# A change to a kernel

A Trainium2 kernel in Tile for eight cores. Each change is traced through the code before it is run; then its result is given, and at the end why.

## The inputs

From the reference program:

~~~python
D_MODEL = 1024
BATCH = 1
SEQ = 1024
DEPTH = 1
GRID_W = 64
CTX_LEN = 256
RET_HEADS = 4
RET_DK = D_MODEL // RET_HEADS
RET_DV = 2 * RET_DK
RET_CHUNK = 128
DIFF_DH = 64
DIFF_HEADS = D_MODEL // (2 * DIFF_DH)
DIFF_BLOCK = 128
D_FF = ((8 * D_MODEL // 3 + 127) // 128) * 128
CONV_W = 3
ROPE_BASE = 10000.0
LN_EPS = 1e-5
RET_Q = RET_HEADS * RET_DK
RET_V = RET_HEADS * RET_DV
DIFF_QK = DIFF_HEADS * 2 * DIFF_DH
DIFF_V = DIFF_HEADS * 2 * DIFF_DH
IN_SIZES = (RET_Q, RET_Q, RET_V, RET_V, DIFF_QK, DIFF_QK, DIFF_V, D_MODEL, D_MODEL)
N_IN = 2 * RET_Q + 2 * RET_V + 2 * DIFF_QK + DIFF_V + 2 * D_MODEL
kernel_name = 'hybrid_retention_diffattn_dit_layer'
_drawn_inputs = setup_float32
def setup_float32(seed: int = 0) -> dict:
    key = jax.random.key(0)
    ks = jax.random.split(key, 24)
    L, D = DEPTH, D_MODEL
    beta = (8.0 * DEPTH) ** -0.25
    def nrm(k, shape, scale):
        return scale * jax.random.normal(k, shape, jnp.float32)
    gamma0 = 1.0 - 2.0 ** (-5.0 - np.arange(RET_HEADS, dtype=np.float32))
    logit0 = jnp.asarray(np.log(gamma0 / (1.0 - gamma0)), jnp.float32)
    return {
        'x': nrm(ks[0], (BATCH, SEQ, D), 1.0),
        'c': nrm(ks[1], (BATCH, D), 1.0),
        'ctx': nrm(ks[2], (BATCH, CTX_LEN, D), 1.0),
        'c_ctx': nrm(ks[3], (D,), 1.0),
        'ln_in_g': 1.0 + nrm(ks[4], (D,), 0.02),
        'ln_in_b': nrm(ks[5], (D,), 0.02),
        'w_mod': nrm(ks[6], (L, D, 6 * D), 0.5 * D ** -0.5),
        'b_mod': nrm(ks[7], (L, 6 * D), 0.02),
        'w_in': nrm(ks[8], (L, D, N_IN), D ** -0.5),
        'b_gate': nrm(ks[9], (L, 2 * D), 0.02),
        'ret_decay_logit': logit0 + nrm(ks[10], (L, 2, RET_HEADS), 0.1),
        'diff_lambda': nrm(ks[11], (L, 4, DIFF_DH), 0.1),
        'diff_subln_g': 1.0 + nrm(ks[12], (L, 2 * DIFF_DH), 0.02),
        'w_ret_out': nrm(ks[13], (L, RET_V, D), RET_V ** -0.5),
        'w_diff_out': nrm(ks[14], (L, DIFF_V, D), DIFF_V ** -0.5),
        'w_o': nrm(ks[15], (L, D, D), beta * D ** -0.5),
        'ln1_g': 1.0 + nrm(ks[16], (L, D), 0.02),
        'ln1_b': nrm(ks[17], (L, D), 0.02),
        'w_up': nrm(ks[18], (L, D, 2 * D_FF), D ** -0.5),
        'conv_w': nrm(ks[19], (L, CONV_W, D_FF), CONV_W ** -0.5),
        'conv_b': nrm(ks[20], (L, D_FF), 0.02),
        'w_down': nrm(ks[21], (L, D_FF, D), beta * D_FF ** -0.5),
        'ln2_g': 1.0 + nrm(ks[22], (L, D), 0.02),
        'ln2_b': nrm(ks[23], (L, D), 0.02),
    }
def setup_float32(seed=0):
    import zlib
    import numpy as np
    out = dict(_drawn_inputs(seed))
    spreads = {}
    factors = {'ctx': 4.415,
     'c_ctx': 3.025,
     'ln_in_g': 2.85,
     'b_mod': 4.496,
     'b_gate': 49.618,
     'ret_decay_logit': 26.12,
     'diff_lambda': 8.0,
     'diff_subln_g': 64.0,
     'ln1_g': 7.673,
     'ln1_b': 7.745,
     'conv_b': 24.853,
     'ln2_g': 7.934,
     'ln2_b': 8.21,
     'ln_in_b': 5.235}
    for name, (base, spread) in spreads.items():
        noise = np.random.default_rng([zlib.crc32(name.encode()), seed]).standard_normal(out[name].shape)
        drawn = base * np.exp(spread * noise) if base else spread * noise
        out[name] = jnp.asarray(drawn.astype(out[name].dtype))
    for name, factor in factors.items():
        out[name] = (out[name] * factor).astype(out[name].dtype)
    return out
def setup_inputs():
    return {k: jnp.asarray(v).astype(jnp.bfloat16) for k, v in setup_float32(0).items()}
~~~

## The kernel

This version passes the check below. Parts that the changes do not touch are left out, as marked.

~~~python
import numpy as np
import ml_dtypes
from contextlib import ExitStack
import concourse.bass as bass
from concourse import mybir
BF = mybir.dt.bfloat16
F32 = mybir.dt.float32
F32R = mybir.dt.float32r
F16 = mybir.dt.float16
AF = mybir.ActivationFunctionType
OP = mybir.AluOpType
AX = mybir.AxisListType.X
EPS = 1e-5
ALPHA = 2.0 ** 0.25
GROUP = [list(range(8))]
OFF_QR, OFF_KR, OFF_VR, OFF_GR = 0, 1024, 2048, 4096
OFF_QD, OFF_KD, OFF_VD, OFF_GATE = 6144, 7168, 8192, 9216
NFF = 22
NW = 8
NW2 = 8
C_COSR, C_SINR = 0, 1024
C_WV = 2048
C_QF, C_QB = 2052, 2308
C_DP, C_DN = 2564, 3076
C_END = 3588
def input_shard_spec():
    m = ("core_a", "core_b", "hbm")
    return {"x": (None, m, None), "ctx": (None, m, None)}
def _axial(head_dim):
    half = head_dim // 2
    inv = (10000.0 ** (-(np.arange(0, half, 2, dtype=np.float32) / half))).astype(np.float32)
    row = np.repeat(np.arange(16, dtype=np.float32), 64)
    col = np.tile(np.arange(64, dtype=np.float32), 16)
    return np.concatenate([row[:, None] * inv, col[:, None] * inv], axis=-1)
def _table_r():
    t = np.zeros((128, C_END), np.float32)
    ar = _axial(256).T
    t[:, C_COSR:C_COSR + 1024] = np.cos(ar)
    t[:, C_SINR:C_SINR + 1024] = np.sin(ar)
    p = np.arange(128)
    q = np.arange(256)
    t[:, C_QF:C_QF + 256] = q + 1
    t[:, C_QB:C_QB + 256] = 256 - q
    for r in range(2):
        t[:, C_WV + r] = 255 - (r * 128 + p)
        t[:, C_WV + 2 + r] = r * 128 + p
        d = q[None, :] - (r * 128 + p)[:, None]
        t[:, C_DP + r * 256:C_DP + (r + 1) * 256] = np.maximum(d, 0)
        t[:, C_DN + r * 256:C_DN + (r + 1) * 256] = np.maximum(-d, 0)
    return t.astype(ml_dtypes.bfloat16)
def _table_d():
    ad = np.tile(_axial(64).T, (4, 1))
    return np.concatenate([np.cos(ad), np.sin(ad)], axis=1).astype(np.float16)
def _table_i():
    t = np.zeros((128, 256), np.float32)
    t[:, 0:128] = np.eye(128)
    for p in range(128):
        if p % 64 < 32:
            t[p + 32, 128 + p] = -1.0
        else:
            t[p - 32, 128 + p] = 1.0
    return t
def kernel(tc, ins, outs):
    nc = tc.nc
    out = outs[0]
    V, S, G, T, SP = nc.vector, nc.scalar, nc.gpsimd, nc.tensor, nc.sync
    pid = nc.partition_id()
    hd = pid // 2
    x, ctx = ins["x"][0], ins["ctx"][0]
    w_in = ins["w_in"][0].rearrange("(k p) n -> p k n", p=128)
    w_mod = ins["w_mod"][0].rearrange("(k p) n -> p k n", p=128)
    w_up = ins["w_up"][0].rearrange("(k p) n -> p k n", p=128)
    w_down = ins["w_down"][0].rearrange("(k p) n -> p k n", p=128)
    w_ret = ins["w_ret_out"][0].rearrange("(k p) n -> p k n", p=128)
    w_dif = ins["w_diff_out"][0].rearrange("(k p) n -> p k n", p=128)
    w_o = ins["w_o"][0].rearrange("(k p) n -> p k n", p=128)
    tab_i = nc.inline_tensor(_table_i(), name="tabi")
    tab_d = nc.inline_tensor(_table_d(), name="tabd")
    tab_r = nc.inline_tensor(_table_r(), name="tabr")
    with ExitStack() as es:
        cp = es.enter_context(tc.sbuf_pool(name="const", bufs=1))
        wp = es.enter_context(tc.sbuf_pool(name="wring", bufs=NW))
        pp = es.enter_context(tc.psum_pool(name="ps", bufs=1))
        def B(name, dt=F32):
            return pp.tile([128, 512 if dt == F32 else 1024], dt, name=name, tag="B", bufs=8)
        def W(name, dt=BF):
            return wp.tile([128, 4096 if dt in (BF, F16) else 2048], dt, name=name, tag="W")
        def const(shape, dt, name):
            return cp.tile(shape, dt, name=name)
        def kv(ap, k=8):
            return ap.rearrange("p (k n) -> p k n", k=k)
        def rows(ap):
            return ap.rearrange("(n f) -> n f", f=128)
        def sync(a, b):
            tc.add_manual_dep(a.ins, b.ins.name, mybir.DependencyInfo(mybir.DependencyClass.Sync, mybir.DependencyReason.DATA), reason="pace")
        def after(a, b):
            tc.add_manual_dep(a.ins, b.ins.name, mybir.DependencyInfo(mybir.DependencyClass.NoSync, mybir.DependencyReason.DATA), reason="order")
        chain, gate = [], []
        def ld(o_, i_, depth=2):
            d = SP.dma_start(out=o_, in_=i_)
            if len(chain) >= depth:
                sync(d, chain[-depth])
            elif gate:
                sync(d, gate[0])
            chain.append(d)
            return d
        sEarly = ExitStack()
        ep = sEarly.enter_context(tc.sbuf_pool(name="early", bufs=1))
        ap_ = sEarly.enter_context(tc.sbuf_pool(name="attn", bufs=1))
        tp = sEarly.enter_context(tc.sbuf_pool(name="tmp", bufs=2))
        def at(shape, dt, name):
            return ap_.tile(shape, dt, name=name)
        def et(shape, dt, name):
            return ep.tile(shape, dt, name=name)
        xo = W("xo")
        xown, cown = xo[:, 0:1024], xo[0:32, 1024:2048]
        SP.dma_start(out=xown, in_=x)
        SP.dma_start(out=cown, in_=ctx)
        identf = ep.tile([128, 256], F32, name="identf", tag="pt", bufs=10)
        SP.dma_start(out=identf[:], in_=tab_i[:, :])
        vecA = const([16, 128], BF, "vecA")
        S.dma_start(out=vecA[0:8, :], in_=rows(ins["c"][0]))
        S.dma_start(out=vecA[8:16, :], in_=rows(ins["c_ctx"][:]))
        lg = const([128, 2], BF, "lg")
        S.dma_start(out=lg[:], in_=ins["ret_decay_logit"][0][:, bass.ds(hd, 1)].rearrange("a b -> b a").partition_broadcast(128).rearrange("p b a -> p (b a)"))
        wm1 = kv(xo[:, 2048:4096])
        SP.dma_start(out=wm1, in_=w_mod[:, :, bass.ds(pid * 256, 256)])
        wqk = W("wqk", F16)
        wqkd = kv(wqk[:, 0:2048].bitcast(BF))
        SP.dma_start(out=wqkd[:, :, 128:256], in_=w_in[:, :, bass.ds(pid * 128 + OFF_KD, 128)])
        SP.dma_start(out=wqkd[:, :, 0:128], in_=w_in[:, :, bass.ds(pid * 128 + OFF_QD, 128)])
        vec1 = const([80, 128], BF, "vec1")
        pos1, r = {}, 0
        for nm, ap, n in [("lig", ins["ln_in_g"][:], 8),
                          ("lib", ins["ln_in_b"][:], 8), ("bmod", ins["b_mod"][0], 48),
                          ("l1g", ins["ln1_g"][0], 8), ("l1b", ins["ln1_b"][0], 8)]:
            SP.dma_start(out=vec1[r:r + n, :], in_=rows(ap))
            pos1[nm] = (r, r + n)
            r += n
        tabd = wqk[:, 2048:4096]
        ident = const([128, 128], BF, "ident")
        ident16 = const([128, 128], F16, "ident16")
        rotf = const([128, 128], F32R, "rotf")
        mod1 = const([128, 4], F32, "mod1")
        mod1r = const([128, 8, 4], F32, "mod1r")
        mod2 = const([128, 4], F32, "mod2")
        mod2r = const([128, 8, 4], F32, "mod2r")
        xT16 = const([128, 8, 128], F16, "xT16")
        cT16 = const([128, 8, 32], F16, "cT16")
        HK = [(0, 3), (3, 6), (6, 8)]
        hxt = []
        for i, (a, b) in enumerate(HK):
            w = W("hx%d" % i, F16)
            hxt.append(w[:, 0:8 * (b - a) * 128].rearrange("p (r f) -> p r f", r=8))
        hct = w[:, 2048:4096].rearrange("p (r f) -> p r f", r=8)
        mhalf = const([128, 4], F32, "mhalf")
        G.memset(mhalf[:], -0.5)
        def rsqrt(dst, src, n, scale=None, np_=128):
            tmp = const([128, n], F32, "rs_" + dst.name)
            if scale is None:
                V.tensor_scalar(out=tmp[0:np_, :], in0=src, scalar1=EPS, scalar2=None, op0=OP.add)
            else:
                V.tensor_scalar(out=tmp[0:np_, :], in0=src, scalar1=scale, scalar2=EPS, op0=OP.mult, op1=OP.add)
            return G.tensor_tensor(out=dst[0:np_, :], in0=tmp[0:np_, :], in1=mhalf[0:np_, 0:n], op=OP.pow)
        mv = const([128, 2, 2], F32, "mv")
        xrow = const([128, 1024], F16, "xrow")
        crow = ep.tile([32, 1024], F16, name="crow", tag="pt", bufs=10)
        def ln_stats(a, src, np_):
            st = const([128, 2, 6], F32, "st%d" % a)
            bn = [V.bn_stats(st[0:np_, i, :], src[:, i * 512:(i + 1) * 512]) for i in range(2)]
            aggr = V.bn_aggr(mv[0:np_, a, :], st[0:np_].rearrange("p a b -> p (a b)"))
            rs = const([128, 1], F32, "rs0_%d" % a)
            return bn, aggr, rsqrt(rs, mv[0:np_, a, 1:2], 1, np_=np_), rs
        _, aggr, powx, rsx = ln_stats(0, xown, 128)
        after(V.tensor_copy(ident16[:], identf[:, 0:128]), aggr)
        idc = V.tensor_copy(ident[:], identf[:, 0:128])
        after(idc, aggr)
        xri = V.tensor_scalar(out=xrow[:], in0=xown, scalar1=mv[:, 0, 0:1], scalar2=rsx[:], op0=OP.subtract, op1=OP.mult)
        identr = const([128, 128], F32R, "identr")
        S.copy(identr[:], identf[:, 0:128])
        S.copy(rotf[:], identf[:, 128:256])
        colA = const([128, 16], F32, "colA")
        ps = B("colps", BF)
        colT = T.transpose(ps[:, 0:16], vecA[:], ident[0:16, 0:16])
        V.tensor_copy(colA[:], ps[:, 0:16])
        cth = const([128, 16], F32, "cth")
        S.activation(cth[:], colA[:], AF.Tanh, scale=0.5)
        ch = const([128, 16], F32, "ch")
        V.tensor_scalar(out=ch[:], in0=colA[:], scalar1=0.5, scalar2=None, op0=OP.mult)
        condf = const([128, 16], F32, "condf")
        condi = V.scalar_tensor_tensor(out=condf[:], in0=cth[:], scalar=1.0, in1=ch[:], op0=OP.add, op1=OP.mult)
        after(condi, xri)
        cond = const([128, 8, 4], BF, "cond")
        V.tensor_copy(cond[:, :, 0:2].rearrange("p k s -> p s k"), condf[:].rearrange("p (s k) -> p s k", s=2))
        V.tensor_tensor(out=cond[:, :, 2:4].rearrange("p k s -> p s k"), in0=condf[:].rearrange("p (s k) -> p s k", s=2),
                        in1=cond[:, :, 0:2].rearrange("p k s -> p s k"), op=OP.subtract)
        for i, (a, b) in enumerate(HK):
            ps = B("psx%d" % i, F16)
# ... lines 199 to 208 left out
        for b in range(2):
            for k in range(8):
                m1i = T.matmul(ps[:, b * 4:b * 4 + 4], wm1[:, k, b * 128:(b + 1) * 128], cond[:, k, :], start=(k == 0), stop=(k == 7))
                after(m1i, xt)
        V.tensor_reduce(mod1[:].rearrange("p (b s) -> p b s", b=2), ps[:, 0:8].rearrange("p (b h s) -> p b s h", b=2, h=2), axis=AX, op=OP.add)
        bn, _, _, rsc = ln_stats(1, cown, 32)
        for x_ in bn:
            after(x_, xcp)
        V.tensor_scalar(out=crow[:], in0=cown, scalar1=mv[0:32, 1, 0:1], scalar2=rsc[0:32, :], op0=OP.subtract, op1=OP.mult)
# ... lines 218 to 229 left out
        V.tensor_scalar(out=la[:], in0=lgf[:], scalar1=-1.0, scalar2=None, op0=OP.mult)
        V.tensor_tensor(out=lb_[:], in0=lgf[:], in1=la[:], op=OP.min)
        after(S.activation(le[:], lb_[:], AF.Exp), xca)
        S.activation(ll[:], le[:], AF.Ln, bias=1.0)
        V.tensor_scalar(out=lm[:], in0=lgf[:], scalar1=0.0, scalar2=None, op0=OP.min)
        V.tensor_tensor(out=ld_[:], in0=lm[:], in1=ll[:], op=OP.subtract)
# ... lines 236 to 239 left out
        def c1(nm):
            return col1[:, pos1[nm][0]:pos1[nm][1]]
        hT = at([128, 8, 1024], BF, "hT")
        hcT = at([128, 8, 256], BF, "hcT")
# ... lines 244 to 246 left out
        GB = const([128, 2, 2, 8], F32, "GB")
        mdone = []
        cc0 = tc.collective(replica_groups=GROUP, shared_outs=[mod1r[:], hct] + hxt, sems=5)
        with cc0 as cc:
            incs = []
            for i, (a, b) in enumerate(HK):
                incs.append(cc.remote_dma_broadcast_einops(hxt[i], xT16[:, a:b, :].rearrange("p k t -> p (k t)"), remote_sem=cc.sems[i], repeat="R p f -> S p R f"))
                if i == 0:
                    incm = cc.remote_dma_broadcast_einops(mod1r[:], mod1[:], remote_sem=cc.sems[3], repeat="R p f -> S p R f")
            incc = cc.remote_dma_broadcast_einops(hct, cT16[:].rearrange("p k t -> p (k t)"), remote_sem=cc.sems[4], repeat="R p f -> S p R f")
            cc.wait_inc(cc.sems[3], incm, acquire=[mod1r[:]])
            m1 = mod1r[:].rearrange("p r (b s) -> p s (r b)", s=2)
            for s in range(2):
                sc = const([128, 8], F32, "sc%d" % s)
                V.scalar_tensor_tensor(out=sc[:], in0=m1[:, s, 8:16], scalar=1.0, in1=bm[:, 8:16], op0=OP.add, op1=OP.add)
                V.tensor_tensor(out=GB[:, s, 0, :], in0=c1("lig"), in1=sc[:], op=OP.mult)
                tb = const([128, 8], F32, "tb%d" % s)
                V.tensor_tensor(out=tb[:], in0=c1("lib"), in1=sc[:], op=OP.mult)
                tb2 = const([128, 8], F32, "tbb%d" % s)
                V.tensor_tensor(out=tb2[:], in0=m1[:, s, 0:8], in1=bm[:, 0:8], op=OP.add)
                V.tensor_tensor(out=GB[:, s, 1, :], in0=tb[:], in1=tb2[:], op=OP.add)
            for i, (a, b) in enumerate(HK):
                cc.wait_inc(cc.sems[i], incs[i], acquire=[hxt[i]])
                hv = hxt[i].rearrange("p r (k t) -> p r k t", t=128)
                for k in range(a, b):
                    mdone.append(V.tensor_scalar(out=hT[:, k, :].rearrange("p (r t) -> p r t", r=8), in0=hv[:, :, k - a, :], scalar1=GB[:, 0, 0, k:k + 1], scalar2=GB[:, 0, 1, k:k + 1], op0=OP.mult, op1=OP.add))
            cc.wait_inc(cc.sems[4], incc, acquire=[hct])
            hv = hct.rearrange("p r (k t) -> p r k t", t=32)
            for k in range(8):
# ... lines 276 to 278 left out
        for k in range(8):
            hownl = G.tensor_scalar(out=hown[:, k, :], in0=xT16[:, k, :], scalar1=GB[:, 0, 0, k:k + 1], scalar2=GB[:, 0, 1, k:k + 1], op0=OP.mult, op1=OP.add)
        wgt_ = W("wgr")
        wgv, tabc = kv(wgt_[:, 0:2048]), wgt_[:, 2048:4096]
        wv = W("wv")
        wvv = kv(wv[:, 0:3072])
        ld(tabd, tab_d[:, :])
        ld(wvv[:, :, 0:128], w_in[:, :, bass.ds(pid * 128 + OFF_VD, 128)])
        ld(wvv[:, :, 128:384], w_in[:, :, bass.ds(pid * 256 + OFF_VR, 256)])
        ld(wgv, w_in[:, :, bass.ds(pid * 256 + OFF_GR, 256)])
        vec2 = const([105, 128], BF, "vec2")
        pos2, r = {}, 0
        for nm, ap, n in [("bg", ins["b_gate"][0], 16), ("cb", ins["conv_b"][0], 22),
                          ("cw0", ins["conv_w"][0][0], 22), ("cw1", ins["conv_w"][0][1], 22),
                          ("cw2", ins["conv_w"][0][2], 22), ("sub", ins["diff_subln_g"][0], 1)]:
            SP.dma_start(out=vec2[r:r + n, :], in_=rows(ap))
            pos2[nm] = (r, r + n)
            r += n
        dl = const([128, 4, 64], BF, "dl")
        SP.dma_start(out=dl[:], in_=ins["diff_lambda"][0].partition_broadcast(128))
        wr = W("wr")
        wrv = kv(wr[:])
# ... lines 301 to 303 left out
        tabr = ep.tile([128, 1024], BF, name="tabr", tag="pt", bufs=10)
        tabm = ep.tile([128, 1024], BF, name="tabm", tag="pt", bufs=10)
        SP.dma_start(out=tabr[:, 0:516], in_=tab_r[:, C_WV:C_DP])
        SP.dma_start(out=tabm[:], in_=tab_r[:, C_DP:C_END])
        wgate = []
        for i in range(3):
# ... lines 310 to 313 left out
        wm2v = kv(wm2[:])
        ld(wm2v, w_mod[:, :, bass.ds(pid * 512 + 2048, 512)])
        w = W("wgate3")
        ld(kv(w[:]), w_in[:, :, OFF_GATE + 3 * 512:OFF_GATE + 4 * 512])
        wgate.append(kv(w[:]))
        def hx(k, h):
            return hT[:, k, h * 512:(h + 1) * 512]
        def hc(k):
            return hcT[:, k, :]
        def htok(k, tt):
            return hT[:, k, tt * 128:(tt + 1) * 128] if tt < 8 else hcT[:, k, (tt - 8) * 128:(tt - 7) * 128]
        late = []
        vaug = et([128, 10, 129], BF, "vaug")
# ... lines 327 to 360 left out
        def qk_mm(i, k):
            which, h = grp[i]
            T.matmul(qkps[i][:], wqkd[:, k, which * 128:(which + 1) * 128], hx(k, h), start=(k == 0), stop=(k == 7))
        rlast_ = []
        def rope_mul(i):
            which, h = grp[i]
            ab = []
            for o in range(2):
                t = tp.tile([128, 512], F32R, name="ropeab", tag="rf", bufs=4)
                V.tensor_tensor(out=t[:], in0=qkps[i][:], in1=tabd[:, o * 1024 + h * 512:o * 1024 + h * 512 + 512], op=OP.mult)
                ab.append(t)
            return ab
        def rope_dif(i, ab):
            which, h = grp[i]
            dstt = (qaug, kaug)[which]
            sl = slice(h * 512, h * 512 + 512)
            ps2 = B("rotps")
            T.matmul(ps2[:], identr[:], ab[0][:], start=True, stop=False)
            T.matmul(ps2[:], rotf[:], ab[1][:], start=False, stop=True)
            for c in range(2):
                pr = slice(c * 64, c * 64 + 64)
                rlast_.append(S.copy(dstt[c][pr, sl], ps2[pr, :]))
        for k in range(6):
            for i in range(4):
# ... lines 385 to 395 left out
        for c in range(2):
            pr = slice(c * 64, c * 64 + 64)
            S.copy(kaug[c][pr, 1024:1280], kcps[pr, 0:256])
        queue = []
        def pull(t):
            while queue and t > 0:
                c, f = queue.pop(0)
                f()
                t -= c
        def u_v(tt):
            ps = B("vps")
            for k in range(8):
                T.matmul(ps[:, 0:384], htok(k, tt), wvv[:, k, :], start=(k == 0), stop=(k == 7))
            S.copy(vaug[:, tt, 0:128], ps[:, 0:128])
            S.copy(vr[:, tt, :], ps[:, 128:384])
        tg = const([128, 16, 128], BF, "tg")
        bgh = const([128, 16], F32, "bgh")
        def u_tg(ct):
            ps = B("gtps")
            wv_ = wgate[ct // 4]
            for k in range(8):
                T.matmul(ps[:, 0:128], wv_[:, k, (ct % 4) * 128:(ct % 4 + 1) * 128], hown[:, k, :], start=(k == 0), stop=(k == 7))
            S.activation(tg[:, ct, :], ps[:, 0:128], AF.Tanh, scale=0.5, bias=bgh[:, ct:ct + 1])
        def u_gr(tt):
            ps = B("gps")
            for k in range(8):
                T.matmul(ps[:, 0:256], htok(k, tt), wgv[:, k, :], start=(k == 0), stop=(k == 7))
            th = tp.tile([128, 256], BF, name="th")
            S.activation(th[:], ps[:, 0:256], AF.Tanh, scale=0.5)
            V.scalar_tensor_tensor(out=sgA[:, tt, :], in0=th[:], scalar=1.0, in1=ps[:, 0:256], op0=OP.add, op1=OP.mult)
        rraw = {}
        def u_qr(which, h, j):
            dstt, scl = ((qT, 1.0), (kT, 1.0 / 16))[which]
            sl = slice(h * 512, h * 512 + 512)
            ps = B("qrps")
            for k in range(8):
                T.matmul(ps[:], wrv[:, k, which * 256 + j * 128:which * 256 + (j + 1) * 128], hx(k, h), start=(k == 0), stop=(k == 7))
            raw = tp.tile([128, 512], BF, name="rraw%d" % j, tag="rt", bufs=6)
            V.tensor_scalar(out=raw[:], in0=ps[:], scalar1=scl, scalar2=None, op0=OP.mult)
            rraw[j] = raw
            if j == 1:
                cos = tabc[:, C_COSR + h * 512:C_COSR + h * 512 + 512]
                sin = tabc[:, C_SINR + h * 512:C_SINR + h * 512 + 512]
                for j in range(2):
                    e = V if j == 0 else G
                    t1 = tp.tile([128, 512], BF, name="rt1%d" % j, tag="rt", bufs=6)
                    t2 = tp.tile([128, 512], BF, name="rt2%d" % j, tag="rt", bufs=6)
                    e.tensor_tensor(out=t1[:], in0=rraw[j][:], in1=cos, op=OP.mult)
                    e.tensor_tensor(out=t2[:], in0=rraw[1 - j][:], in1=sin, op=OP.mult)
                    e.tensor_tensor(out=dstt[:, j, sl], in0=t1[:], in1=t2[:], op=OP.subtract if j == 0 else OP.add)
        def u_kc(j):
            ps = B("kcps2")
            for k in range(8):
                T.matmul(ps[:, 0:256], wrv[:, k, 256 + j * 128:256 + (j + 1) * 128], hc(k), start=(k == 0), stop=(k == 7))
            S.activation(kT[:, j, 1024:1280], ps[:, 0:256], AF.Copy, scale=1.0 / 16)
        knat = at([128, 10, 256], BF, "knat")
        def u_kn(tt):
            ps = B("knps", BF)
            for j in range(2):
                T.transpose(ps[:, j * 128:(j + 1) * 128], kT[:, j, tt * 128:(tt + 1) * 128], ident[:])
            V.tensor_copy(knat[:, tt, :], ps[:, 0:256])
# ... lines 457 to 465 left out
        def c2(nm):
            return col2[:, pos2[nm][0]:pos2[nm][1]]
        lq = const([128, 2, 64], F32, "lq")
        ls = const([128, 2], F32, "ls")
# ... lines 470 to 476 left out
        def small_params():
            ps = B("colps", BF)
            T.transpose(ps[:, 0:105], vec2[:], ident[0:105, 0:105])
            V.tensor_copy(col2[:], ps[:, 0:105])
            V.tensor_scalar(out=bgh[:], in0=c2("bg"), scalar1=0.5, scalar2=None, op0=OP.mult)
            after(V.tensor_tensor(out=lq[:], in0=dl[:, 0:4:2, :], in1=dl[:, 1:4:2, :], op=OP.mult), mdone[-1])
            V.tensor_reduce(ls[:], lq[:], axis=AX, op=OP.add)
            S.activation(lex[:], ls[:], AF.Exp)
            V.tensor_tensor(out=nlam[:], in0=lex[:, 1:2], in1=lex[:, 0:1], op=OP.subtract)
            V.tensor_scalar(out=nlam[:], in0=nlam[:], scalar1=-0.2, scalar2=None, op0=OP.add)
            V.tensor_scalar(out=sub8[:], in0=c2("sub"), scalar1=0.8, scalar2=None, op0=OP.mult)
        def decays():
# ... lines 489 to 493 left out
            mk1 = tp.tile([128, 512], BF, name="mk1", tag="rt", bufs=6)
            mk2 = tp.tile([128, 512], BF, name="mk2", tag="rt", bufs=6)
# ... lines 496 to 498 left out
            for r_ in range(2):
                d_ = mk[:, r_ * 384:r_ * 384 + 128]
                after(V.tensor_tensor(out=d_, in0=d_, in1=ident[:], op=OP.add), mdone[-1])
        def mx_unit(qt):
            for j in range(2):
                pss = []
                for c in range(2):
                    pr = slice(c * 64, c * 64 + 64)
                    ps = B("mxps")
                    T.matmul(ps[:], qaug[c][pr, qt * 128:(qt + 1) * 128], kaug[c][pr, j * 512:(j + 1) * 512], start=True, stop=True)
                    pss.append(ps)
                for c in range(2):
                    V.tensor_reduce(nmx[:, c, qt, j:j + 1], pss[c][:], axis=AX, op=OP.max, negate=True)
        def mx_ctx(q0):
            pss = []
            for c in range(2):
                ps = B("mxps")
                pss.append(ps)
            for j in range(2):
                for c in range(2):
                    pr = slice(c * 64, c * 64 + 64)
                    T.matmul(pss[c][:, j * 256:(j + 1) * 256], qaug[c][pr, (q0 + j) * 128:(q0 + j + 1) * 128], kaug[c][pr, 1024:1280], start=True, stop=True)
            for c in range(2):
                V.tensor_reduce(nmx[:, c, q0:q0 + 2, 2:3], pss[c][:].rearrange("p (a b) -> p a b", a=2), axis=AX, op=OP.max, negate=True)
        def mx_fin(half, mid):
            hs = slice(half * 4, half * 4 + 4)
            for c, colp in [(0, 64), (1, 0)]:
                V.tensor_reduce(Mz[:, hs, colp:colp + 1], nmx[:, c, hs, :], axis=AX, op=OP.min)
            mid()
            ps = B("mzps", BF)
            for j in range(4):
                T.transpose(ps[:, j * 128:(j + 1) * 128], Mz[:, half * 4 + j, :], ident[:])
            sl = slice(half * 512, half * 512 + 512)
            V.tensor_copy(qaug[0][64:65, sl], ps[64:65, 0:512])
            V.tensor_copy(qaug[1][0:1, sl], ps[0:1, 0:512])
        ssq = at([128, 8], F32, "ssq")
        P = {}
        def sc_unit(half, kt):
            sl = slice(half * 512, half * 512 + 512)
            pt = ep.tile([128, 2, 512], BF, name="pt", tag="pt", bufs=10)
            for c in range(2):
                ps = B("scps")
                T.matmul(ps[:], kaug[c][:, kt * 128:(kt + 1) * 128], qaug[c][:, sl], start=True, stop=True)
                S.activation(pt[:, c, :], ps[:], AF.Exp, scale=0.125)
            P[half, kt] = pt
        osb = {}
        def pv_unit(half, j):
            qt = half * 4 + j
            if j == 0:
                osb[half] = tp.tile([128, 4, 128], F32, name="osb", bufs=1)
# ... lines 549 to 554 left out
            rc = tp.tile([128, 2], F32, name="rc")
            V.reciprocal(rc[:], pv[:, :, 128])
            rl = tp.tile([128, 1], F32, name="rl")
            V.tensor_tensor(out=rl[:], in0=rc[:, 1:2], in1=nlam[:], op=OP.mult)
            o1 = tp.tile([128, 128], F32, name="o1")
            V.tensor_scalar(out=o1[:], in0=pv[:, 1, 0:128], scalar1=rl[:], scalar2=None, op0=OP.mult)
            V.scalar_tensor_tensor(out=ob[:, j, :], in0=pv[:, 0, 0:128], scalar=rc[:, 0:1], in1=o1[:], op0=OP.mult, op1=OP.add)
            sq = tp.tile([128, 128], BF, name="sq")
            S.activation(sq[:], ob[:, j, :], AF.Square, accum_out=ssq[:, qt:qt + 1])
        rss = {}
        def o_rs(half):
            rss[half] = const([128, 4], F32, "rso%d" % half)
            rsqrt(rss[half], ssq[:, half * 4:half * 4 + 4], 4, scale=1.0 / 128)
        def o_fin(half):
            rs = rss[half]
            ps = B("otps", BF)
            for j in range(4):
                on = tp.tile([128, 128], BF, name="on")
                V.tensor_scalar(out=on[:], in0=osb[half][:, j, :], scalar1=rs[:, j:j + 1], scalar2=None, op0=OP.mult)
                T.transpose(ps[:, j * 128:(j + 1) * 128], on[:], ident[:])
            V.tensor_scalar(out=oA[:, half * 4:half * 4 + 4, :].rearrange("p a b -> p (a b)"), in0=ps[:, 0:512], scalar1=sub8[:], scalar2=None, op0=OP.mult)
        Sb = [[None] * 4 for _ in range(2)]
        S32 = [tp.tile([128, 512], F32, name="S32_%d" % s, tag="rf", bufs=4) for s in range(2)]
        def st_unit(i, s):
# ... lines 579 to 582 left out
            for r_ in range(2):
                vt = tp.tile([128, 256], BF, name="vt%d" % r_)
# ... lines 585 to 591 left out
            else:
                V.scalar_tensor_tensor(out=S32[s][:], in0=S32[s][:], scalar=gC[:, s:s + 1], in1=ps[:], op0=OP.mult, op1=OP.add)
            sb = at([128, 512], BF, "Sb%d_%d" % (s, tgt))
            S.copy(sb[:], S32[s][:])
            Sb[s][tgt] = sb
        ams, qfs = {}, {}
        def am_unit(n):
            ps = B("aps")
            for kt in range(2):
                for j in range(2):
                    T.matmul(ps[:, kt * 256:(kt + 1) * 256], kT[:, j, n * 256 + kt * 128:n * 256 + (kt + 1) * 128], qT[:, j, n * 256:(n + 1) * 256], start=(j == 0), stop=(j == 1))
            am = tp.tile([128, 512], BF, name="am", bufs=2)
            V.tensor_tensor(out=am[:], in0=ps[:], in1=mk[:], op=OP.mult)
            qf = tp.tile([128, 2, 2, 256], BF, name="qf", bufs=2)
            for s_ in range(2):
                for j in range(2):
                    V.tensor_tensor(out=qf[:, s_, j, :], in0=qT[:, j, n * 256:(n + 1) * 256], in1=qdec[:, s_, :], op=OP.mult)
            ams[n], qfs[n] = am, qf
# ... lines 610 to 627 left out
        def u_mm():
            m2 = mod2r[:].rearrange("p r b -> p (r b)")
            V.tensor_tensor(out=mm[:], in0=m2, in1=bm[:, 16:48], op=OP.add)
        def u_grow(gi, half):
            lo, sc_ = ((0, 0.5), (24, 1.0))[gi]
            ps = B("growps")
            dgs = []
            for j in range(4):
                dg = tp.tile([128, 128], BF, name="dg", bufs=2)
                V.tensor_scalar(out=dg[:], in0=ident[:], scalar1=mm[:, lo + half * 4 + j:lo + half * 4 + j + 1], scalar2=sc_, op0=OP.mult, op1=OP.mult)
                dgs.append(dg)
            for j in range(4):
                T.matmul(ps[:, j * 128:(j + 1) * 128], ones[:], dgs[j][:], start=True, stop=True)
            S.copy(growt[gi][:, half * 512:(half + 1) * 512], ps[:])
# ... lines 642 to 650 left out
        for b in range(4):
            for k in range(8):
                T.matmul(ps[:, b * 4:b * 4 + 4], wm2v[:, k, b * 128:(b + 1) * 128], cond[:, k, :], start=(k == 0), stop=(k == 7))
        V.tensor_reduce(mod2[:], ps[:, 0:16].rearrange("p (b h s) -> p b s h", b=4, h=2)[:, :, 0, :], axis=AX, op=OP.add)
        with tc.collective(replica_groups=GROUP, shared_outs=[mod2r[:]], sems=1) as cc:
            inc = cc.remote_dma_broadcast_einops(mod2r[:], mod2[:], remote_sem=cc.sems[0], repeat="R p f -> S p R f")
            cc.wait_inc(cc.sems[0], inc, acquire=[mod2r[:]])
        queue += tg_units
        for kt in range(10):
# ... lines 660 to 666 left out
        def early_pv():
            pv_unit(0, 0)
            pv_unit(0, 1)
# ... lines 670 to 703 left out
        pull(2.0)
        with tc.collective(replica_groups=GROUP, shared_outs=[oR[:], ysR[:], ysT_[:]], sems=4, stream="a2a") as cc:
            y_unit(0)
            am_unit(2)
            y_unit(1)
            o_fin(1)
            i1 = cc.remote_dma_broadcast_einops(oR[:], oA[:], remote_sem=cc.sems[0], rearrange="R p S f -> S p R f")
            am_unit(3)
            y_unit(2)
            y_unit(3)
            queue += gr_units[4:]
            i4 = cc.remote_dma_broadcast_einops(ysT_[:], ysA[:], remote_sem=cc.sems[3], rearrange="R p S f -> S p R f")
            i3 = cc.remote_dma_broadcast_einops(yR, yA[:], remote_sem=cc.sems[2], rearrange="R p S f -> S p R f")
            pull(100)
            i2 = cc.remote_dma_broadcast_einops(sgR, sgA[:], remote_sem=cc.sems[1], rearrange="R p S f -> S p R f")
            cc.wait_inc(cc.sems[0], i1, acquire=[oR[:]])
            dummy = const([128, 1], BF, "dummy")
            gate2 = G.tensor_copy(dummy[:], oR[:, 0, 0:1])
            cc.wait_inc(cc.sems[3], i4, acquire=[ysT_[:]])
            cc.wait_inc(cc.sems[2], i3, acquire=[yR])
            cc.wait_inc(cc.sems[1], i2, acquire=[sgR])
        sEarly.close()
        wp2 = es.enter_context(tc.sbuf_pool(name="wring2", bufs=1, reuse_waits="tile"))
        tk = es.enter_context(tc.sbuf_pool(name="tok", bufs=1, reuse_waits="tile"))
        order = ["E0", "E1", "E2", "E3", "E4", "E5", "E6"] + (["E7"] if NW2 == 8 else []) + ["W"] * 7 + ["E0", "E1", "W", "E2", "E3", "E4", "E5", "E6"]
        def W2(name):
            t = order.pop(0)
            if t == "W":
                return wp.tile([128, 4096], BF, name=name, tag="W")
            return wp2.tile([128, 4096], BF, name=name, tag=t)
        for i in range(2):
            w = W2("wo%d" % i)
            ld(w[:].rearrange("p (k n) -> p k n", k=4), w_o[:, i * 4:(i + 1) * 4, :])
            wo.append(w)
        def tt_(shape, dt, name, bufs=1):
            return tk.tile(shape, dt, name=name, bufs=bufs)
        rowt = {}
        def load_rows(nms):
            for nm in nms:
                ap = ins[nm][:] if nm.startswith("ln_in") else ins[nm][0]
                rowt[nm] = tt_([128, 1024], BF, "row_" + nm)
                sync(SP.dma_start(out=rowt[nm][:], in_=ap.partition_broadcast(128)), gate2)
        def upload(base, name):
            res = []
            for i in range(6):
                n = 512 if i < 5 else 256
                w = W2(name + str(i))
                wv_ = w[:, 0:8 * n].rearrange("p (k n) -> p k n", k=8)
                if name == "wupg" and i == 2:
                    gate[:] = [gate2]
                    chain.clear()
                    load_rows(["ln_in_g", "ln_in_b"])
                ld(wv_, w_up[:, :, base + i * 512:base + i * 512 + n])
                res.append(wv_)
            return res
        wgt = upload(2816, "wupg")
        GB2 = const([128, 2, 8], F32, "GB2")
        sc2 = const([128, 8], F32, "sc2c")
        V.tensor_scalar(out=sc2[:], in0=mm[:, 16:24], scalar1=1.0, scalar2=None, op0=OP.add)
        V.tensor_tensor(out=GB2[:, 0, :], in0=c1("l1g"), in1=sc2[:], op=OP.mult)
        tb3 = const([128, 8], F32, "tb3")
        V.tensor_tensor(out=tb3[:], in0=c1("l1b"), in1=sc2[:], op=OP.mult)
        V.tensor_tensor(out=GB2[:, 1, :], in0=tb3[:], in1=mm[:, 8:16], op=OP.add)
        axr = tt_([128, 1024], BF, "axr")
        V.tensor_tensor(out=axr[:], in0=xrow[:], in1=rowt["ln_in_g"][:], op=OP.mult)
        V.tensor_tensor(out=axr[:], in0=axr[:], in1=rowt["ln_in_b"][:], op=OP.add)
        V.tensor_scalar(out=axr[:], in0=axr[:], scalar1=ALPHA, scalar2=None, op0=OP.mult)
        mvy = tt_([128, 4, 2], F32, "mvy")
        for h in range(4):
            V.bn_aggr(mvy[:, h, :], ysT_[:, 2 * h:2 * h + 2, :].rearrange("p a b -> p (a b)"))
        rsy = const([128, 4], F32, "rsy")
        rsqrt(rsy, mvy[:, :, 1], 4)
        V.tensor_scalar(out=rsy[:], in0=rsy[:], scalar1=0.5, scalar2=None, op0=OP.mult)
        ysT = tt_([128, 16, 128], BF, "ysT")
        for h in range(4):
            yn = tt_([128, 512], BF, "yn", bufs=2)
            V.tensor_scalar(out=yn[:], in0=yR[:, 2 * h:2 * h + 2, :].rearrange("p a b -> p (a b)"), scalar1=mvy[:, h, 0:1], scalar2=rsy[:, h:h + 1], op0=OP.subtract, op1=OP.mult)
            ys = tt_([128, 512], BF, "ys", bufs=2)
            V.tensor_tensor(out=ys[:], in0=yn[:], in1=sgR[:, 2 * h:2 * h + 2, :].rearrange("p a b -> p (a b)"), op=OP.mult)
            ps = B("ystps", BF)
            for j in range(4):
                T.transpose(ps[:, j * 128:(j + 1) * 128], ys[:, j * 128:(j + 1) * 128], ident[:])
            S.copy(ysT[:, h * 4:h * 4 + 4, :].rearrange("p a b -> p (a b)"), ps[:, 0:512])
        z2 = tt_([128, 8, 128], BF, "z2")
        for ct in range(8):
            ps = B("ydps")
            for k in range(8):
                T.matmul(ps[:, 0:128], wdif[k // 4][:, (k % 4) * 1024 + ct * 128:(k % 4) * 1024 + (ct + 1) * 128], oR[:, k, :], start=(k == 0), stop=(k == 7))
            V.scalar_tensor_tensor(out=z2[:, ct, :], in0=tg[:, 8 + ct, :], scalar=1.0, in1=ps[:, 0:128], op0=OP.add, op1=OP.mult)
        zT = tt_([128, 8, 128], BF, "zT")
        for ct in range(8):
            ps = B("yrps")
            for k in range(16):
                T.matmul(ps[:, 0:128], wret[k // 4][:, (k % 4) * 1024 + ct * 128:(k % 4) * 1024 + (ct + 1) * 128], ysT[:, k, :], start=(k == 0), stop=(k == 15))
            z1 = tt_([128, 128], BF, "z1", bufs=2)
            V.scalar_tensor_tensor(out=z1[:], in0=tg[:, ct, :], scalar=1.0, in1=ps[:, 0:128], op0=OP.add, op1=OP.mult)
            V.tensor_tensor(out=zT[:, ct, :], in0=z1[:], in1=z2[:, ct, :], op=OP.add)
        def res_ln(ps, grow, res, name):
            r1 = tt_([128, 1024], BF, "ln_r")
            stt = tt_([128, 2, 6], F32, name + "st")
            for i in range(2):
                sl = slice(i * 512, (i + 1) * 512)
                V.tensor_tensor(out=r1[:, sl], in0=ps[i][:], in1=grow[:, sl], op=OP.mult)
                V.tensor_tensor(out=r1[:, sl], in0=r1[:, sl], in1=res[:, sl], op=OP.add)
                V.bn_stats(stt[:, i, :], r1[:, sl])
            mvv = tt_([128, 2], F32, name + "mv")
            V.bn_aggr(mvv[:], stt[:].rearrange("p a b -> p (a b)"))
            rs = const([128, 1], F32, name + "rs")
            rsqrt(rs, mvv[:, 1:2], 1)
            xh = tt_([128, 1024], BF, name + "xh")
            V.tensor_scalar(out=xh[:], in0=r1[:], scalar1=mvv[:, 0:1], scalar2=rs[:], op0=OP.subtract, op1=OP.mult)
            return xh
        ps = [B("mixps%d" % i) for i in range(2)]
        for i in range(2):
            for k in range(8):
                T.matmul(ps[i][:], zT[:, k, :], wo[k // 4][:, (k % 4) * 1024 + i * 512:(k % 4) * 1024 + (i + 1) * 512], start=(k == 0), stop=(k == 7))
        xh1 = res_ln(ps, growt[0], axr, "ln1")
        h2 = tt_([128, 8, 130], BF, "h2")
        pst = [B("h2ps%d" % i, BF) for i in range(2)]
        for k in range(8):
            T.transpose(pst[k % 2][:, k // 2 * 128:(k // 2 + 1) * 128], xh1[:, k * 128:(k + 1) * 128], ident[:])
        for k in range(8):
            src = pst[k % 2][:, k // 2 * 128:(k // 2 + 1) * 128]
            if k % 2:
                S.activation(h2[:, k, 1:129], src, AF.Identity, scale=GB2[:, 0, k:k + 1], bias=GB2[:, 1, k:k + 1])
            else:
                V.tensor_scalar(out=h2[:, k, 1:129], in0=src, scalar1=GB2[:, 0, k:k + 1], scalar2=GB2[:, 1, k:k + 1], op0=OP.mult, op1=OP.add)
        edge = tt_([128, 8, 2], BF, "edge")
        V.tensor_copy(edge[:], h2[:, :, 1:129:127])
        edges = tt_([128, 10, 16], BF, "edges")
        V.memset(edges[:], 0.0)
        with tc.collective(replica_groups=GROUP, shared_outs=[edges[:]], sems=1) as cc:
            inc = cc.remote_dma_broadcast_einops(edges[:, 1:9, :], edge[:].rearrange("p k t -> p (k t)"), remote_sem=cc.sems[0], repeat="R p f -> S p R f")
            cc.wait_inc(cc.sems[0], inc, acquire=[edges[:]])
        ev = edges[:].rearrange("p s (k t) -> p s k t", t=2)
        V.tensor_copy(h2[:, :, 0:1], ev[:, bass.ds(pid, 1), :, 1:2].rearrange("p s k t -> p (s k) t"))
        V.tensor_copy(h2[:, :, 129:130], ev[:, bass.ds(pid + 2, 1), :, 0:1].rearrange("p s k t -> p (s k) t"))
        gat = tt_([128, NFF, 128], BF, "gat")
        wut = upload(0, "wupu")
        wdn = []
        for i in range(6):
            n = 4 if i < 5 else 2
            w = W2("wdn%d" % i)
            wv_ = w[:, 0:n * 1024].rearrange("p (k n) -> p k n", k=n)
            ld(wv_, w_down[:, i * 4:i * 4 + n, :])
            wdn.append(wv_)
        load_rows(["ln1_g", "ln1_b", "ln2_g", "ln2_b"])
        ax1 = tt_([128, 1024], BF, "ax1")
        V.tensor_scalar(out=ax1[:], in0=xh1[:], scalar1=ALPHA, scalar2=None, op0=OP.mult)
        for g4 in range(6):
            n = 4 if g4 < 5 else 2
            ps = B("gaps")
            for j in range(n):
                for k in range(8):
                    T.matmul(ps[:, j * 128:(j + 1) * 128], wgt[g4][:, k, j * 128:(j + 1) * 128], h2[:, k, 1:129], start=(k == 0), stop=(k == 7))
            S.copy(gat[:, g4 * 4:g4 * 4 + n, :].rearrange("p a b -> p (a b)"), ps[:, 0:n * 128])
        act = tt_([128, NFF, 128], BF, "act")
        for g3 in range(8):
            n = 3 if g3 < 7 else 1
            ps = B("upps")
            a3 = tt_([128, 3, 128], BF, "a3", bufs=2)
            for j in range(n):
                t = g3 * 3 + j
                u = ps[:, j * 130:(j + 1) * 130]
                for k in range(8):
                    T.matmul(u, wut[t // 4][:, k, (t % 4) * 128:(t % 4 + 1) * 128], h2[:, k, :], start=(k == 0), stop=(k == 7))
            a1 = tt_([128, 3, 128], BF, "a1", bufs=3)
            a2 = a1
            for j in range(n):
                t = g3 * 3 + j
                S.activation(a1[:, j, :], ps[:, j * 130 + 1:j * 130 + 129], AF.Identity, scale=c2("cw1")[:, t:t + 1], bias=c2("cb")[:, t:t + 1])
            for j in range(n):
                t = g3 * 3 + j
                V.scalar_tensor_tensor(out=a2[:, j, :], in0=ps[:, j * 130:j * 130 + 128], scalar=c2("cw0")[:, t:t + 1], in1=a1[:, j, :], op0=OP.mult, op1=OP.add)
            for j in range(n):
                t = g3 * 3 + j
                V.scalar_tensor_tensor(out=a3[:, j, :], in0=ps[:, j * 130 + 2:j * 130 + 130], scalar=c2("cw2")[:, t:t + 1], in1=a2[:, j, :], op0=OP.mult, op1=OP.add)
            ge = tt_([128, 3, 128], BF, "ge", bufs=2)
            S.activation(ge[:, 0:n, :], a3[:, 0:n, :], AF.Gelu)
            V.tensor_tensor(out=act[:, g3 * 3:g3 * 3 + n, :], in0=ge[:, 0:n, :], in1=gat[:, g3 * 3:g3 * 3 + n, :], op=OP.mult)
        V.tensor_tensor(out=ax1[:], in0=ax1[:], in1=rowt["ln1_g"][:], op=OP.mult)
        V.tensor_scalar(out=rowt["ln1_b"][:], in0=rowt["ln1_b"][:], scalar1=ALPHA, scalar2=None, op0=OP.mult)
        V.tensor_tensor(out=ax1[:], in0=ax1[:], in1=rowt["ln1_b"][:], op=OP.add)
        ps = [B("dnps%d" % i) for i in range(2)]
        for i in range(2):
            for t in range(NFF):
                dn = T.matmul(ps[i][:], act[:, t, :], wdn[t // 4][:, t % 4, i * 512:(i + 1) * 512], start=(t == 0), stop=(t == NFF - 1))
                if i == 0 and t == NFF - 1:
                    dn0 = dn
                if i == 1 and t >= 12:
                    after(dn, dn0)
        xh2 = res_ln(ps, growt[1], ax1, "ln2")
        fin = tt_([128, 1024], BF, "fin")
        o = out[0].rearrange("(t p) d -> p t d", p=128)
        for i in range(2):
            sl = slice(i * 512, (i + 1) * 512)
            every = W2("every%d" % i)
            ev_ = every[:].rearrange("p (r f) -> p r f", r=8)
            V.tensor_tensor(out=fin[:, sl], in0=xh2[:, sl], in1=rowt["ln2_g"][:, sl], op=OP.mult)
            V.tensor_tensor(out=fin[:, sl], in0=fin[:, sl], in1=rowt["ln2_b"][:, sl], op=OP.add)
            with tc.collective(replica_groups=GROUP, shared_outs=[every[:]], sems=1) as cc:
                inc = cc.remote_dma_broadcast_einops(ev_, fin[:, sl], remote_sem=cc.sems[0], repeat="R p f -> S p R f")
                cc.wait_inc(cc.sems[0], inc, acquire=[every[:]])
            SP.dma_start(out=o[:, :, sl], in_=ev_)
~~~

## The check

Each version is built for the chip and then run in the instruction-level simulator with its race detector on. The run must end, and the outputs must be finite and agree with the reference within bounds. A version can fail by a data race, a semaphore race, a deadlock, NaN or inf, wrong values, a read of memory that it has not written, or a refusal by the build. The simulator fills memory that was never written with NaN and refuses most reads of bytes that still belong to an earlier tile. Tile gives a tile its slot at its first write; tiles of one tag take their slots in the order in which the code first writes them, while other ready work may be reordered; a deadlock over slots is found when the kernel is built.

## Change 1, to the kernel above

~~~diff
--- before.py
+++ after.py
@@ -2,6 +2,8 @@
 import ml_dtypes
 from contextlib import ExitStack
 import concourse.bass as bass
+from concourse.libnrt import get_dma_mask_from_physical, logical_to_physical_core_id
+from concourse.replica_groups import CoreAddress
 from concourse import mybir
 BF = mybir.dt.bfloat16
 F32 = mybir.dt.float32
@@ -60,6 +62,11 @@
         else:
             t[p - 32, 128 + p] = 1.0
     return t
+def _route(arm, r):
+    me = logical_to_physical_core_id(arm.logical, arm.node_id_4)
+    to = logical_to_physical_core_id(arm.logical - arm.logical % 8 + r, arm.node_id_4)
+    a = CoreAddress.from_physical(to)
+    return a.pnc, a.rid, get_dma_mask_from_physical(me, to)
 def kernel(tc, ins, outs):
     nc = tc.nc
     out = outs[0]
@@ -858,6 +865,10 @@
                     T.matmul(ps[:, j * 128:(j + 1) * 128], wgt[g4][:, k, j * 128:(j + 1) * 128], h2[:, k, 1:129], start=(k == 0), stop=(k == 7))
             S.copy(gat[:, g4 * 4:g4 * 4 + n, :].rearrange("p a b -> p (a b)"), ps[:, 0:n * 128])
         act = tt_([128, NFF, 128], BF, "act")
+        fin = tt_([128, 1024], BF, "fin")
+        every = [W2("every%d" % i) for i in range(2)]
+        for e in every:
+            G.memset(e[:], 0.0)
         for g3 in range(8):
             n = 3 if g3 < 7 else 1
             ps = B("upps")
@@ -893,15 +904,22 @@
                 if i == 1 and t >= 12:
                     after(dn, dn0)
         xh2 = res_ln(ps, growt[1], ax1, "ln2")
-        fin = tt_([128, 1024], BF, "fin")
         o = out[0].rearrange("(t p) d -> p t d", p=128)
-        for i in range(2):
-            sl = slice(i * 512, (i + 1) * 512)
-            every = W2("every%d" % i)
-            ev_ = every[:].rearrange("p (r f) -> p r f", r=8)
-            V.tensor_tensor(out=fin[:, sl], in0=xh2[:, sl], in1=rowt["ln2_g"][:, sl], op=OP.mult)
-            V.tensor_tensor(out=fin[:, sl], in0=fin[:, sl], in1=rowt["ln2_b"][:, sl], op=OP.add)
-            with tc.collective(replica_groups=GROUP, shared_outs=[every[:]], sems=1) as cc:
-                inc = cc.remote_dma_broadcast_einops(ev_, fin[:, sl], remote_sem=cc.sems[0], repeat="R p f -> S p R f")
-                cc.wait_inc(cc.sems[0], inc, acquire=[every[:]])
-            SP.dma_start(out=o[:, :, sl], in_=ev_)
+        with tc.collective(replica_groups=GROUP, shared_outs=[e[:] for e in every], sems=2, stream="fin") as cc:
+            for i in range(2):
+                sl = slice(i * 512, (i + 1) * 512)
+                ev_ = every[i][:].rearrange("p (r f) -> p r f", r=8)
+                V.tensor_tensor(out=fin[:, sl], in0=xh2[:, sl], in1=rowt["ln2_g"][:, sl], op=OP.mult)
+                V.tensor_tensor(out=fin[:, sl], in0=fin[:, sl], in1=rowt["ln2_b"][:, sl], op=OP.add)
+                for arm in tc.SwitchCoreId([mybir.EngineType.Pool], n=128):
+                    rank = arm.logical % 8
+                    pnc, rid, mask = _route(arm, 0)
+                    cc.remote_dma(ev_[:, rank, :], fin[:, sl], remote_sem=cc.sems[i], pid=pnc, routing_id=rid, dma_engine_mask=mask)
+                    if rank == 0:
+                        n = 0
+                        for r in range(8):
+                            me = logical_to_physical_core_id(arm.logical + r, arm.node_id_4)
+                            to = logical_to_physical_core_id(arm.logical, arm.node_id_4)
+                            n += bin(get_dma_mask_from_physical(me, to)).count("1")
+                        cc.wait_inc(cc.sems[i], n, acquire=[every[i][:]])
+                SP.dma_start(out=o[:, :, sl], in_=ev_)
~~~

### Trace

1. The diff, hunk by hunk.
 - Imports: `get_dma_mask_from_physical`, `logical_to_physical_core_id`, `CoreAddress`. No buffers.
 - `_route(arm, r)`: returns a core number, a routing id and a DMA engine mask from this core to rank `r` of its group of 8.
 - After `act`: `fin` ([128,1024] BF, pool tok) and both `every` tiles (W2, 4096 BF) move earlier, and `G.memset(e[:], 0.0)` is added for each.
 - Tail: two broadcast collectives become one with `sems=2, stream="fin"`. A Pool `SwitchCoreId` sends `fin[:, sl]` to `ev_[:, rank, :]` on rank 0, waits only on rank 0, and the SP store to `o` stays for every core.

2. Slots of `every`. The list `order` is E0..E7, seven W, then E0, E1, W, E2..E6. Calls so far are wo 2, wupg 6, wupu 6, wdn 6, so 20 names are popped. Entry 20 is E4 and entry 21 is E5, both before and after the change, since no `W2` call lies between the old place and the new one. Earlier E4 holds wupg2 (E2 is wupg0) and E5 holds wupg3. That leaves 23 - 22 = 1 entry unused.

3. Does the memset overwrite live weights? wupg2 and wupg3 are read by the `gaps` matmuls as `wgt[2]` and `wgt[3]`, in the loop that ends just above the memsets. No later line reads `wgt`; the `upps` loop reads `wut`. Tile makes the first write of each new tile wait for the old tile's accessors, and these matmuls depend on `h2` and loaded weights only, not on `every`. No cycle arises from the earlier first write.

4. The memset operand. `e[:]` is an SBUF tile, 4096 bf16 per partition, on GpSimd; the Trainium skill lists memset among that engine's operations and forbids it only PSUM. The following Pool work is `rsqrt`'s `G.tensor_tensor` in the last `res_ln`, on other tiles. GpSimd cores are not mutually ordered by program order, but neither instruction reads what the other wrote.

5. `fin`. It keeps its shape and single buffer in tok, and first use is still the two V operations on `sl`. `rowt["ln2_g"]` and `rowt["ln2_b"]` are loaded long before. For i=0 columns 0..511 are written and sent, for i=1 columns 512..1023. The i=1 write touches other bytes than the i=0 send reads, and no later line rewrites `fin`. Space growth is nil, because the same tiles exist under the same tags.

6. Can a peer's data land on rank 0 before rank 0's memset, and then be wiped? The memsets precede the collective, and both tiles are named in `shared_outs=[e[:] for e in every]`. The earlier collectives use the same list to guard destinations such as `edges`, which is also memset before its collective. The readiness signal is thus expected to follow the memset. How raw `remote_dma` takes that signal is not printed, so a small doubt stays.

7. Shapes of one send. `ev_` is [128, 8, 512]; `ev_[:, rank, :]` is [128, 512], and `fin[:, sl]` is [128, 512], both bf16. For rank 0 the destination is elements 0..511 of the row, for rank 3 it is 1536..2047, for rank 7 it is 3584..4095. The eight senders cover disjoint pieces and together the whole 4096 elements.

8. Semaphores. Rank 0 waits on `cc.sems[i]` for `n`, the sum over r = 0..7 of set bits in the mask from rank r to rank 0. In an arm with rank 0, `arm.logical` is a multiple of 8, so `arm.logical + r` gives the eight peers and `arm.logical` the target. Sender r computes the mask from itself to `arm.logical - arm.logical % 8 + 0`, the same pair. If each engine in a mask adds one, the total matches. The Trainium skill says each participating engine posts a +1 once its data landed; for a remote transfer with a mask it does not say the count. The two trips have separate semaphores, so i=1 sends cannot fill the i=0 count.

9. Could the wait hang? Rank 0 issues its own send before its wait, in the same arm. Ranks 1..7 have no wait in their arms, so they proceed from i=0 to i=1 without needing rank 0 beyond readiness. No circle of waits shows. With `n=128`, 128 arms are built, 16 of them with a wait; a core takes one arm.

10. Who now receives data? The call is `_route(arm, 0)` in every arm, so the target is always rank 0. The removed `remote_dma_broadcast_einops(ev_, fin[:, sl], ..., repeat="R p f -> S p R f")` delivered each piece to all eight cores, and its `wait_inc` ran on all eight. After the change ranks 1..7 receive nothing in `every`.

11. What do ranks 1..7 then store? `SP.dma_start(out=o[:, :, sl], in_=ev_)` sits outside the switch, so each core runs it. On rank 0 the source is the gathered result. On rank 5 the only writer of `every[0]` and `every[1]` is `G.memset(e[:], 0.0)`, so rank 5 stores zeros over all 1024 x 1024 entries of its `out`. There is no NaN and no unwritten read, because the memset covers all 4096 elements of both tiles.

12. Is the store on rank 0 ordered after arrival? The wait carries `acquire=[every[i][:]]`, and the SP store reads the same tile, so the traced dependency covers it. The source view `ev_` is the one acquired.

13. Does a core's `out` other than rank 0's count? `input_shard_spec` splits only `x` and `ctx` and nothing printed splits or reduces the output. The earlier version made each of the eight cores hold and store the full result, at the price of a broadcast. If every core's `out` is compared, seven of the eight are all zero and cannot agree with a layer-normed result scaled by `ln2_g` and shifted by `ln2_b`. If only the first core's output is read, the values there are right. If `out` were one buffer shared by all cores, eight unordered full stores would already have stood in the earlier version, so separate buffers are the likelier reading.

14. Weighing. The slot moves, the memset and the shapes close; the readiness and engine-count doubts are small and rest on unseen builder behaviour. The one certain effect, on every schedule, is that cores 1..7 write finite zeros as the result. Whether the check looks there is the open point, and the wording that the outputs must agree with the reference favours comparing them. The forecast is wrong values; should it pass instead, the riskiest access is the peers' write into rank 0's `every`, closed by `shared_outs` together with the rank 0 `cc.wait_inc(cc.sems[i], n, acquire=[every[i][:]])`.

Verdict before the run: it gives wrong values (chance of passing: 39 in 100).

### Result

The version passed the check.

## Why change 1 passed

A near version read memory that it had not written, or went out of bounds:

~~~text
concourse.bass_interp.WorkerFailure: Worker process crashed during simulation: 2 (exit code 1), 3 (exit code 1), 4 (exit code 1), 5 (exit code 1), 6 (exit code 1), 7 (exit code 1), 8 (exit code 1)
Worker 2 raised RuntimeError: Attempt to read data for sbuf tensor every0_2561 (id: 335) accessed memory that's potentially conflicting with
- wupg2_1957 (line 740, id: 274)
(The other workers' errors are in this exception's `raised`, and on stderr.)
~~~

From that version to this one:

~~~diff
--- before.py
+++ after.py
@@ -868,4 +868,6 @@
         fin = tt_([128, 1024], BF, "fin")
         every = [W2("every%d" % i) for i in range(2)]
+        for e in every:
+            G.memset(e[:], 0.0)
         for g3 in range(8):
             n = 3 if g3 < 7 else 1
~~~

The place most likely to break is `SP.dma_start(out=o[:, :, sl], in_=ev_)`. It stands outside the core switch, so all eight cores read `every[i]`, yet each arm calls `_route(arm, 0)`, so only rank 0 receives pieces.

On ranks 1 to 7 the only writer is `G.memset(e[:], 0.0)`. It gives the tile its slot and fills all 4096 elements, so the store reads zeros. The near version lacks those two lines. There `every0` takes tag E4, which `wupg2` held, and worker 2 is refused a read conflicting with `wupg2`; workers 3 to 8 crash too, with their errors not printed. Worker 1, likely rank 0, is not listed. The message does not reach `every1`; by the same count it would conflict with `wupg3` in E5 (not run).

The rule is the one the message shows: most reads of bytes that still belong to an earlier tile, this store's among them, are refused.

On rank 0 eight sends cover 8 x 512 elements. `wait_inc` holds no engine; it makes the store, which reads the acquired tile after the join, wait for the largest announced count, and the join pads the other arms.

Seven cores therefore store zeros and the version still passes. Likely the comparison takes rank 0's output; no printed line states which cores are compared.

On a chip. No chip run of this version is shown, and a pass in the simulator leaves that open.

The trace in hindsight. Step 14 went wrong. Step 13 rightly saw the fork, "If only the first core's output is read, the values there are right", and step 14 chose comparison of every core's `out` without any line that says so. The code pointed the other way: `_route(arm, 0)`, the wait under `if rank == 0` and the zero fill together build a gather to one core, with the memset making the other cores' stores readable. That is evidence of the intended output, though not a statement of the checker's rule.

Step 11 rightly found the zeros and that the memset prevents an unwritten read. Step 2's slots recount correctly, E4 over `wupg2` and E5 over `wupg3`, as the message confirms for the first.

Step 9 argued from waits that hold an arm. The declaration executes nothing, and the join pads ranks 1 to 7 up to rank 0's count; its conclusion of no hang stands. Step 8's count `n` was left open; the pass supports it for the simulator only.

To carry over. When a broadcast becomes a gather to one core but every core still stores the gathered tile, check that each other core has written it locally, and establish which cores' outputs are compared before calling their contents wrong.
